# A change to a kernel

A Trainium2 kernel in Tile. Each change is traced through the code before it is run; then its result is given, and at the end why.

## The inputs

From the reference program:

~~~python
D_MODEL = 1024
BATCH = 1
SEQ = 256
DEPTH = 2
MEM_LEN = 256
LRU_WIDTH = D_MODEL // 2
LRU_BLOCKS = 8
LRU_BLOCK_DIM = LRU_WIDTH // LRU_BLOCKS
LRU_CONV = 4
LRU_C = 8.0
NSA_HEADS = 8
NSA_KV_HEADS = 2
HEAD_DIM = 64
CMP_LEN = 32
CMP_STRIDE = 16
CMP_HIDDEN = 128
SEL_BLOCK = 64
SEL_TOP = 16
WINDOW = 512
NSA_QBLOCK = 64
ROPE_THETA = 500000.0
ROT_DIM = HEAD_DIM // 4
SC_WIDTH = D_MODEL
SC_CONV = 3
XA_HEADS = 4
XA_HEAD_DIM = D_MODEL // XA_HEADS
N_GROUPS = 4
EXPERTS_PER_GROUP = 4
N_EXPERTS = N_GROUPS * EXPERTS_PER_GROUP
TOP_K = 2
D_EXPERT = D_MODEL // 2
EPS = 1e-6
NEG = -1e30
FORCE = 1e9
N_EVEN = (DEPTH + 1) // 2
N_ODD = DEPTH // 2
MIX_WIDTH = LRU_WIDTH + NSA_HEADS * HEAD_DIM
EVEN_SPLITS = (LRU_WIDTH, LRU_WIDTH, NSA_HEADS * HEAD_DIM) + (NSA_KV_HEADS * HEAD_DIM,) * 6 + (NSA_HEADS * 3,)
EVEN_PROJ = int(sum(EVEN_SPLITS))
EVEN_OFFSETS = tuple(int(o) for o in np.cumsum(EVEN_SPLITS)[:-1])
kernel_name = 'hybrid_rglru_nsa_shortconv_hmoe'
~~~

The reference program's inputs, by name, type and shape:

~~~text
x: float32 [1, 256, 1024]
mem: float32 [1, 256, 1024]
positions: int32 [1, 256]
norm_mix: float32 [2, 1024]
norm_xattn: float32 [2, 1024]
norm_mem: float32 [2, 1024]
norm_ffn: float32 [2, 1024]
norm_final: float32 [1024]
even_w_in: float32 [1, 1024, 2328]
even_w_out: float32 [1, 1024, 1024]
lru_conv_w: float32 [1, 4, 512]
lru_conv_b: float32 [1, 512]
lru_w_r: float32 [1, 8, 64, 64]
lru_b_r: float32 [1, 512]
lru_w_i: float32 [1, 8, 64, 64]
lru_b_i: float32 [1, 512]
lru_lambda: float32 [1, 512]
nsa_cmp_pos_k: float32 [1, 32, 64]
nsa_cmp_w1_k: float32 [1, 2048, 128]
nsa_cmp_w2_k: float32 [1, 128, 64]
nsa_cmp_pos_v: float32 [1, 32, 64]
nsa_cmp_w1_v: float32 [1, 2048, 128]
nsa_cmp_w2_v: float32 [1, 128, 64]
odd_w_in: float32 [1, 1024, 3072]
odd_conv_w: float32 [1, 3, 1024]
odd_w_out: float32 [1, 1024, 1024]
xa_wq: float32 [2, 1024, 1024]
xa_wk: float32 [2, 1024, 1024]
xa_wv: float32 [2, 1024, 1024]
xa_wo: float32 [2, 1024, 1024]
moe_w_group: float32 [2, 1024, 4]
moe_b_group: float32 [2, 4]
moe_w_expert: float32 [2, 1024, 16]
moe_b_expert: float32 [2, 16]
moe_w_gate: float32 [2, 16, 1024, 512]
moe_w_up: float32 [2, 16, 1024, 512]
moe_w_down: float32 [2, 16, 512, 1024]
~~~

## The kernel

This version passes the check below. Parts that the changes do not touch are left out, as marked.

~~~python
from contextlib import ExitStack, nullcontext
import numpy as np
import concourse.bass as bass
import concourse.tile as tile
from concourse import mybir
from concourse._compat import with_exitstack
F32 = mybir.dt.float32
F32R = mybir.dt.float32r
BF16 = mybir.dt.bfloat16
F16 = mybir.dt.float16
I32 = mybir.dt.int32
AF = mybir.ActivationFunctionType
ALU = mybir.AluOpType
AX = mybir.AxisListType
PSUM = bass.MemoryType.PSUM
D = 1024
T = 256
TT = 2
J = 8
NEG = -1e30
EPS = 1e-6
NE = 16
DE = 512
CAP = 64
NX = 7
SCALE = 1024.0
BREAK = 4
ROWS_PAIRS = 6
C_GELU = 0.7978845608028654
A_GELU = 0.044715
def bits(v, n):
    m, e = np.frexp(v)
    return float(np.ldexp(np.floor(np.ldexp(m, n)), int(e) - n))
def pieces(v, n, count):
    out = []
    for _ in range(count - 1):
        p = bits(v, n)
        out.append(p)
        v -= p
    out.append(float(np.float32(v)))
    return out
TWO_PI = pieces(6.283185307179586476925286766559, 10, 5)
INV_FREQ = [float(v) for v in (500000.0 ** (-np.arange(8) / 8.0)).astype(np.float32)]
@with_exitstack
def hybrid_trunk_kernel(ctx: ExitStack, tc: tile.TileContext, x, mem, positions, norm_mix, norm_xattn,
                        norm_mem, norm_ffn, norm_final, even_w_in, even_w_out, lru_conv_w, lru_conv_b,
                        lru_w_r, lru_b_r, lru_w_i, lru_b_i, lru_lambda, nsa_cmp_pos_k, nsa_cmp_w1_k,
                        nsa_cmp_w2_k, nsa_cmp_pos_v, nsa_cmp_w1_v, nsa_cmp_w2_v, odd_w_in, odd_conv_w,
                        odd_w_out, xa_wq, xa_wk, xa_wv, xa_wo, moe_w_group, moe_b_group, moe_w_expert,
                        moe_b_expert, moe_w_gate, moe_w_up, moe_w_down, out):
    nc = tc.nc
    V, S, P, G = nc.vector, nc.scalar, nc.tensor, nc.gpsimd
    const = ctx.enter_context(tc.tile_pool(name="const", bufs=1))
    act8 = ctx.enter_context(tc.tile_pool(name="act8", bufs=4))
    kvp = ctx.enter_context(tc.tile_pool(name="kvp", bufs=1))
    spl = ctx.enter_context(tc.tile_pool(name="spl", bufs=3))
    sm = ctx.enter_context(tc.tile_pool(name="sm", bufs=2))
    wpool = ctx.enter_context(tc.tile_pool(name="wpool", bufs=6))
    psum = {t: ctx.enter_context(tc.tile_pool(name="ps" + t, bufs=n, space=PSUM))
            for t, n in (("A", 3), ("B", 2), ("C", 2), ("O", 1))}
    mctx = ExitStack()
    mix = mctx.enter_context(tc.tile_pool(name="mix", bufs=1))
    def bank(tag, name="ps"):
        return psum[tag].tile([128, 512], F32, tag=tag, name=name + tag)
    def busy(w, src, n):
        ps = bank("O", "busy")
        for _ in range(n):
            P.matmul(ps[:, 0:src.free_size()], w, src, start=True, stop=True)
    def b8(name, dt=F32):
        return act8.tile([128, 2048], dt, tag="b8", name=name)
    def x8(shape, name, dt=F32):
        return extra.tile(shape, dt, tag="x", name=name)
    def first(n=4000):
        return tc.high_priority(offset=n)
    ones_b = const.tile([128, 128], BF16, name="ones_b")
    V.memset(ones_b, 1.0)
    busy(ones_b, ones_b[:, None, :].to_broadcast([128, 4, 128]), 16)
    h = const.tile([128, TT, D], F32, name="h")
    for tt in range(TT):
        nc.sync.dma_start(h[:, tt, :], x[0, tt * 128:(tt + 1) * 128, :])
    jp = mix.tile([128, 128], I32, name="jp")
    G.iota(jp, pattern=[[1, 128]], base=0, channel_multiplier=-1)
    ident = const.tile([128, 128], F32, name="ident")
    V.tensor_scalar(ident, jp, 0.0, None, op0=ALU.is_equal)
    ident_b = mix.tile([128, 128], BF16, name="ident_b")
    V.tensor_copy(ident_b, ident)
    caus_b = mix.tile([128, 128], BF16, name="caus_b")
    V.tensor_scalar(caus_b, jp, 0.0, NEG, op0=ALU.is_gt, op1=ALU.mult)
    upper_b = const.tile([128, 128], BF16, name="upper_b")
    V.tensor_scalar(upper_b, jp, 0.0, None, op0=ALU.is_gt)
    iota64 = const.tile([128, CAP], F32, name="iota64")
    G.iota(iota64, pattern=[[1, CAP]], base=1, channel_multiplier=0, allow_small_or_imprecise_dtypes=True)
    earlier = const.tile([128, 4, 4], F32, name="earlier")
    G.iota(earlier, pattern=[[1, 4], [-1, 4]], base=0, channel_multiplier=0, allow_small_or_imprecise_dtypes=True)
    V.tensor_scalar(earlier, earlier, 0.0, None, op0=ALU.is_gt)
    cm_i = mix.tile([128, TT, 15], F32, name="cm_i")
    G.iota(cm_i, pattern=[[128, TT], [-16, 15]], base=-31, channel_multiplier=1,
           allow_small_or_imprecise_dtypes=True)
    cm01 = mix.tile([128, TT, 15], F32, name="cm01")
    V.tensor_scalar(cm01, cm_i, 0.0, None, op0=ALU.is_ge)
    cmneg = mix.tile([128, TT, 15], F32, name="cmneg")
    V.tensor_scalar(cmneg, cm_i, 0.0, NEG, op0=ALU.is_lt, op1=ALU.mult)
    two_id = const.tile([128, 20], F32, name="two_id")
    V.tensor_add(two_id, ident[:, 0:20], ident[:, 64:84])
    mhalf = const.tile([128, 2], F32, name="mhalf")
    V.memset(mhalf, -0.5)
    side = const.tile([128, 2], F32, name="side")
    G.iota(side, pattern=[[127, 2]], base=-63, channel_multiplier=1, allow_small_or_imprecise_dtypes=True)
    V.tensor_scalar(side[:, 0:1], side[:, 0:1], 0.0, None, op0=ALU.is_le)
    V.tensor_scalar(side[:, 1:2], side[:, 1:2], 127.0, None, op0=ALU.is_gt)
    pnum = const.tile([128, 1], F32, name="pnum")
    G.iota(pnum, pattern=[[0, 1]], base=0, channel_multiplier=1, allow_small_or_imprecise_dtypes=True)
    dram = ctx.enter_context(tc.tile_pool(name="rows_of", bufs=1, space=bass.MemoryType.DRAM))
    Yd = [[dram.tile([2 * T, 512], F32, name=f"yd{l}{nh}") for nh in range(2)] for l in range(2)]
    def clear_rows():
        z = mix.tile([128, 512], F32, name="zero", tag="Pu", bufs=2)
        G.memset(z, 0.0)
        for l in range(2):
            for nh in range(2):
                for c in range(4):
                    nc.gpsimd.dma_start(Yd[l][nh][c * 128:(c + 1) * 128, :], z)
    gains = {}
    def load_gain(nm, src, l):
        t = const.tile([128, J], F32, name=f"{nm}{l}")
        nc.sync.dma_start(t, src[l].rearrange("(p j) -> p j", j=J))
        gains[nm, l] = t
    rows = mix.tile([88, 128], F32, name="rows")
# ... lines 128 to 141 left out
    def load_router(l):
        t = const.tile([128, J, 20], F32, name=f"wr{l}")
        nc.sync.dma_start(t[:, :, 0:4], moe_w_group[l].rearrange("(p j) e -> p j e", j=J))
        nc.sync.dma_start(t[:, :, 4:20], moe_w_expert[l].rearrange("(p j) e -> p j e", j=J))
        wr.append(t)
        b = const.tile([128, 20], F32, name=f"rb{l}")
        nc.sync.dma_start(b[:, 0:4], moe_b_group[l:l + 1, :].broadcast_to([128, 4]))
        nc.sync.dma_start(b[:, 4:20], moe_b_expert[l:l + 1, :].broadcast_to([128, 16]))
        rb.append(b)
        g = gains["ffn", l]
        G.tensor_mul(t, t, g[:, :, None].to_broadcast([128, J, 20]))
        G.tensor_scalar(g, g, 1.0 / SCALE, None, op0=ALU.mult)
    def square_sum(src, acc, eng):
        junk = (sm if eng == "S" else mix).tile([128, 512], BF16, name="junk" + eng, tag="junk" + eng, bufs=1)
        if eng == "S":
            S.activation(junk, src, AF.Square, accum_out=acc)
        else:
            V.scalar_tensor_tensor(junk, src, 1.0, src, op0=ALU.mult, op1=ALU.mult, accum_out=acc)
    def sumsq(src, engs="SV"):
        ss = sm.tile([128, 2, TT], F32, name="ss")
        for tt in range(TT):
            for half in range(2):
                square_sum(src[:, tt, half * 512:(half + 1) * 512], ss[:, half, tt:tt + 1], engs[half])
        return ss
    ss_of_h = []
    def h_add(tt, half, ps, ss=None):
        hs = h[:, tt, half * 512:(half + 1) * 512]
        V.tensor_add(hs, hs, ps)
        if ss is not None:
            square_sum(hs, ss[:, half, tt:tt + 1], "S")
    def new_ss():
        ss = sm.tile([128, 2, TT], F32, name="ss2")
        ss_of_h.append(ss)
        return ss
    def rstd_of(ss):
        ms = sm.tile([128, TT], F32, name="ms")
        V.tensor_add(ms, ss[:, 0, :], ss[:, 1, :])
        V.tensor_scalar(ms, ms, 1.0 / D, EPS, op0=ALU.mult, op1=ALU.add)
        rs = sm.tile([128, TT], F32, name="rs")
        G.tensor_tensor(rs, ms, mhalf, op=ALU.pow)
        return rs
    def halves(t):
        return [t[:, tt, :] for tt in range(TT)]
    def norm_T(src, ss, g, name, xs, tags="BC"):
        rs = rstd_of(ss)
        V.tensor_scalar(xs[0], src[:, 0, :], rs[:, 0:1], None, op0=ALU.mult)
        S.activation(xs[1], src[:, 1, :], AF.Copy, scale=rs[:, 1:2])
        hi = b8(name + "h", F32R).rearrange("p (j t) -> p j t", j=J)
        lo = b8(name + "l", F32R).rearrange("p (j t) -> p j t", j=J)
        s4 = [t.rearrange("p (a j) -> p a j", j=J) for t in xs]
        for jp2 in range(J // 2):
            ps = bank(tags[jp2 % len(tags)], "n").rearrange("p (j t) -> p j t", j=2)
# ... lines 194 to 202 left out
    def wtile(shape, name="w"):
        return wpool.tile(shape, F32, tag="w", name=name)
    def load_cols(w2d, c0, n, jlo, jn):
        t = wtile([128, jn, n])
        nc.sync.dma_start(t, w2d.rearrange("(p j) n -> p j n", j=J)[:, jlo:jlo + jn, c0:c0 + n])
        return t
    def load_blk(w2d, c0, n, klo, kn):
        t = wtile([128, kn, n])
        nc.sync.dma_start(t, w2d.rearrange("(k p) n -> p k n", p=128)[:, klo:klo + kn, c0:c0 + n])
        return t
    def split(t):
        a, n = t.shape[1], t.shape[2]
        hi = spl.tile([128, a, n], F32R, tag="hi", name="hi")
        lo = spl.tile([128, a, n], F32R, tag="lo", name="lo")
        S.copy(hi, t)
        V.tensor_sub(lo, t, hi.bitcast(F32))
        return hi, lo
    def unit_splits(t):
        n = t.shape[2]
        per = 1024 // n
        out = []
        for s0 in range(0, t.shape[1], per):
            hi, lo = split(t[:, s0:s0 + per, :])
            out += [(hi[:, jj], lo[:, jj]) for jj in range(per)]
        return out
    def proj_T(loads, xh, xl, ps):
        for load, k0 in loads:
            parts = unit_splits(load())
            for tt in range(TT):
                sl = slice(tt * 128, (tt + 1) * 128)
                for jj, (hi, lo) in enumerate(parts):
                    k = k0 + jj
                    P.matmul(ps[tt], xh[:, k, sl], hi, start=(k == 0), stop=False)
                    P.matmul(ps[tt], xh[:, k, sl], lo, start=False, stop=False)
                    P.matmul(ps[tt], xl[:, k, sl], hi, start=False, stop=(k == J - 1))
            yield
    def proj_F(loads, xh, xl, ps):
        for load, k0 in loads:
# ... lines 241 to 243 left out
            per = 1024 // t.shape[2]
            groups = [range(len(parts))] if k0 + len(parts) == J else [range(i, i + per) for i in range(0, len(parts), per)]
            for js in groups:
                for b in range(nf // 2):
                    for low in range(2):
                        for f in (2 * b, 2 * b + 1):
                            o, fs = ps[b][:, f % 2, :], slice(f * 128, (f + 1) * 128)
                            for jj in js:
                                (hi, lo), k = parts[jj], k0 + jj
                                if low:
                                    P.matmul(o, lo[:, fs], xh[:, k, :], start=False, stop=(k == J - 1),
                                             skip_group_check=True)
                                else:
                                    P.matmul(o, hi[:, fs], xh[:, k, :], start=(k == 0 and f % 2 == 0), stop=False,
                                             skip_group_check=True)
                                    P.matmul(o, hi[:, fs], xl[:, k, :], start=False, stop=False,
                                             skip_group_check=True)
            yield
    def col_loads(w2d, c0, n=512):
        if n == 256:
            return [(lambda: load_cols(w2d, c0, n, 0, 8), 0)]
        return [(lambda j0=j0: load_cols(w2d, c0, n, j0, 4), j0) for j0 in (0, 4)]
    def blk_loads(w2d, c0):
        return [(lambda k0=k0: load_blk(w2d, c0, 512, k0, 4), k0) for k0 in (0, 4)]
    def gen_F(w2d, c0, n, xh, xl, use):
        ps = [bank("A", "F").rearrange("p (f t) -> p f t", f=2) for _ in range(n // 256)]
        for last, _ in enumerate(proj_F(col_loads(w2d, c0, n), xh, xl, ps)):
            if last == (0 if n == 256 else 1):
                for i, b in enumerate(ps):
                    use(i, b)
            yield
    def gen_T(loads, xh, xl, use):
        ps = [bank("A", "T") for _ in range(TT)]
        for last, _ in enumerate(proj_T(loads, xh, xl, ps)):
            if last == 1:
                for tt in range(TT):
                    use(tt, ps[tt])
            yield
    def run(gen, n=10 ** 6):
        for _ in range(n):
            if next(gen, 0) == 0:
                return
    kv_tiles = {}
    def gen_kv(l):
        m = kvp.tile([128, 2048], F32, tag="VM", name=f"mem{l}").rearrange("p (t d) -> p t d", t=TT)
        for tt in range(TT):
            nc.sync.dma_start(m[:, tt, :], mem[0, tt * 128:(tt + 1) * 128, :])
        mh, ml = norm_T(m, sumsq(m, "SS" if l else "SV"), gains["mem", l], f"m{l}", halves(m), tags="BC" if l else "A")
        yield
        KT = kvp.tile([128, J, T], F32, tag="KT", name="KT")
        for half in range(2):
            def use(i, b):
                S.copy(KT[:, half * 4 + 2 * i:half * 4 + 2 * i + 2, :], b)
            yield from gen_F(xa_wk[l], half * 512, 512, mh, ml, use)
        VM = kvp.tile([128, TT, D], F32, tag="VM", name="VM")
        kv_tiles[l] = KT, VM
        for half in range(2):
            def use(tt, b):
                S.copy(VM[:, tt, half * 512:(half + 1) * 512], b)
            yield from gen_T(col_loads(xa_wv[l], half * 512), mh, ml, use)
    def out_proj(loads_of, xh, xl):
        ss = new_ss()
        for half in range(2):
            def use(tt, b):
                h_add(tt, half, b, ss)
            run(gen_T(loads_of(half), xh, xl, use))
    def cross_attn(l, kv, n_before, n_mid):
        run(kv, n_before)
        with first():
            xh, xl = norm_T(h, ss_of_h[-1], gains["xat", l], "xa", halves(x8([128, TT, D], "xs")))
        qT = x8([128, J, T], "qT")
        for half in range(2):
            def use(i, b):
                S.copy(qT[:, half * 4 + 2 * i:half * 4 + 2 * i + 2, :], b)
            run(gen_F(xa_wq[l], half * 512, 512, xh, xl, use))
        run(kv, n_mid)
        KT, VM = kv_tiles[l]
        Pt = x8([128, TT, 4, T], "Pt")
        PT = x8([128, 2, 4, T], "PT")
# ... lines 323 to 325 left out
        def score(u):
            tt, hp = units[u]
            s = sco[u] = bank("B", "s").rearrange("p (h m) -> p h m", h=2)
            for hh in range(2):
                hd = 2 * hp + hh
                for k in range(2):
                    P.matmul(s[:, hh, :], qT[:, 2 * hd + k, tt * 128:(tt + 1) * 128], KT[:, 2 * hd + k, :],
                             start=(k == 0), stop=(k == 1))
        with first():
            score(0)
            score(1)
            for u, (tt, hp) in enumerate(units):
                s = sco.pop(u)
                mx = sm.tile([128, 2], F32, name="xmx")
                V.tensor_reduce(mx, s, axis=AX.X, op=ALU.max)
                nm = sm.tile([128, 2], F32, name="xnm")
                V.tensor_scalar(nm, mx, -scale, None, op0=ALU.mult)
                su = sm.tile([128, 2], F32, name="xsu")
# ... lines 344 to 346 left out
                rc = sm.tile([128, 2], F32, name="xrc")
# ... lines 348 to 370 left out
    def route(mp, l, hT, rs, between):
        lg_ps = bank("C", "lg")[:, 0:T]
        lgT = mp.tile([128, T], F32, name="lgT", tag="s2", bufs=3)
# ... lines 374 to 383 left out
        for tt in range(TT):
            P.matmul(lp[:, tt, :], lgT[:, tt * 128:(tt + 1) * 128], two_id, start=True, stop=True)
        busy(ident, lgT, 6)
        def small(name, *shape):
            return sm.tile([128] + list(shape), F32, name=name, bufs=1)
        NG = 5 * TT
        lo = small("lo", NG, 4)
# ... lines 391 to 394 left out
        scratch = mp.tile([128, 512], F32, name="scratch", tag="s2", bufs=3)
        above, ties = (scratch[:, i * 160:(i + 1) * 160].rearrange("p (g e f) -> p g e f", e=4, f=4) for i in (0, 1))
        V.tensor_tensor(ties, a, b, op=ALU.is_equal)
        V.tensor_mul(ties, ties, earlier[:, None, :, :].to_broadcast([128, NG, 4, 4]))
        V.tensor_tensor(above, a, b, op=ALU.is_gt)
        V.tensor_add(above, above, ties)
        rank = small("rank", NG, 4)
        V.tensor_reduce(rank, above, axis=AX.X, op=ALU.add)
# ... lines 403 to 405 left out
        def experts(x):
            return x.rearrange("p (t g) e -> p t g e", t=TT)[:, :, 1:5, :]
        def group_of(x):
            return x.rearrange("p (t g) e -> p t g e", t=TT)[:, :, 0, :]
        shape = [128, TT, 4, 4]
        gsel = group_of(one)[:, :, :, None].to_broadcast(shape)
        selb = sm.tile([128, TT, NE], BF16, name="selb", bufs=1)
        V.tensor_tensor(selb.rearrange("p t (g e) -> p t g e", g=4), experts(s12), gsel, op=ALU.mult)
        cps = bank("C", "cnt")[:, 0:48].rearrange("p (a e) -> p a e", a=3)
        P.matmul(cps[:, 0, :], upper_b, selb[:, 0, :], start=True, stop=True)
        P.matmul(cps[:, 1, :], ones_b, selb[:, 0, :], start=True, stop=False)
        P.matmul(cps[:, 1, :], upper_b, selb[:, 1, :], start=False, stop=True)
        P.matmul(cps[:, 2, :], ones_b, selb[:, 0, :], start=True, stop=False)
        P.matmul(cps[:, 2, :], ones_b, selb[:, 1, :], start=False, stop=True)
        posm = small("posm", TT, NE)
        V.scalar_tensor_tensor(posm, cps[:, 0:2, :], 1.0, selb, op0=ALU.add, op1=ALU.mult)
        m1, m2 = small("m1", NG), small("m2", NG)
        V.tensor_reduce(m1, lo, axis=AX.X, op=ALU.max)
# ... lines 424 to 436 left out
        wa, wb = small("wa", NG), small("wb", NG)
        V.tensor_scalar(wa, m2, 1.0, None, op0=ALU.add)
        V.reciprocal(wa, wa)
        w5 = wa.rearrange("p (t g) -> p t g", t=TT)
        G.tensor_mul(w5, w5, gs[:, :, None].to_broadcast([128, TT, 5]))
        G.tensor_mul(wb, wa, m2)
        first_w = small("first_w", NG, 4)
        G.tensor_mul(first_w, one, wa[:, :, None].to_broadcast([128, NG, 4]))
        G.tensor_mul(two, two, wb[:, :, None].to_broadcast([128, NG, 4]))
        G.tensor_add(two, two, first_w)
        gate = small("gate", TT, NE)
        G.tensor_tensor(gate.rearrange("p t (g e) -> p t g e", g=4), experts(two), gsel, op=ALU.mult)
        vals = sm.tile([128, TT, NE, 5], BF16, name="vals", bufs=1)
        left = small("left", TT, NE)
        G.tensor_copy(vals[:, :, :, 0], gate)
        G.tensor_sub(left, gate, vals[:, :, :, 0])
        G.tensor_copy(vals[:, :, :, 1], left)
        G.tensor_sub(vals[:, :, :, 2], left, vals[:, :, :, 1])
        G.tensor_copy(vals[:, :, :, 3], pnum[:, :, None].to_broadcast([128, TT, NE]))
        for tt in range(TT):
            G.tensor_scalar(vals[:, tt, :, 4].rearrange("p (g e) -> p g e", g=4), rank[:, tt * 5 + 1:tt * 5 + 5, :],
                            2.0, float(tt - 8), op0=ALU.mult, op1=ALU.add)
        cmax = small("cmax", 1)
        V.tensor_reduce(cmax, cps[:, 2, :], axis=AX.X, op=ALU.max)
        over = sm.tile([128, 1], I32, name="over", bufs=1)
        V.tensor_scalar(over, cmax, float(-CAP), None, op0=ALU.add)
        return gate, vals, posm, over
    def dispatch(mp, l, xs, gate, vals, posm, e0, n, by_rows):
        Pm = mp.tile([128, TT, n, CAP], F16, name="Pm", tag="s2", bufs=3)
        PG = None if by_rows else mp.tile([128, TT, n, CAP], F32, name="PG", tag="s2", bufs=3)
        for tt in range(TT):
            V.tensor_tensor(Pm[:, tt], iota64[:, None, :].to_broadcast([128, n, CAP]),
                            posm[:, tt, e0:e0 + n, None].to_broadcast([128, n, CAP]), op=ALU.is_equal)
            if not by_rows:
                G.tensor_tensor(PG[:, tt], Pm[:, tt],
                                gate[:, tt, e0:e0 + n, None].to_broadcast([128, n, CAP]), op=ALU.mult)
        N = n * CAP
        Xg = [mp.tile([128, J, 128], F32, name="XgT", tag="XgT", bufs=2) for _ in range(n // 2)]
        per = 512 // N
        def gather(lo, hi):
            banks = {}
            for j0 in range(lo, hi, per):
                ps = bank("B", "g").rearrange("p (j s) -> p j s", j=per)
                for jj in range(per):
                    i = 0
                    for tt in range(TT):
                        for part in xs:
                            P.matmul(ps[:, jj, :], part[:, tt, :, j0 + jj],
                                     Pm[:, tt].rearrange("p e s -> p (e s)"), start=(i == 0), stop=(i == 3))
                            i += 1
                banks[j0] = ps
            for pi in range(n // 2):
                for j in range(lo, hi):
                    src, g = banks[j // per * per][:, j % per, pi * 128:(pi + 1) * 128], gains["ffn", l][:, j:j + 1]
                    if j % 2:
                        S.activation(Xg[pi][:, j, :], src, AF.Copy, scale=g)
                    else:
                        V.tensor_scalar(Xg[pi][:, j, :], src, g, None, op0=ALU.mult)
        pairs = [[X] for X in Xg]
        def rest():
            for pi in range(n // 2):
                if by_rows:
                    vp = bank("C", "pt")[:, 0:10]
                    for tt in range(TT):
                        P.matmul(vp, Pm[:, tt, 2 * pi:2 * pi + 2, :].rearrange("p e s -> p (e s)"),
                                 vals[:, tt, e0 + 2 * pi:e0 + 2 * pi + 2, :].rearrange("p e c -> p (e c)"),
                                 start=(tt == 0), stop=(tt == TT - 1))
                    v2 = sm.tile([128, 2, 5], F32, name="v2")
                    V.tensor_tensor(v2, vp.rearrange("p (e c) -> p e c", e=2),
                                    side[:, :, None].to_broadcast([128, 2, 5]), op=ALU.mult)
                    V.tensor_add(v2[:, 0, :], v2[:, 0, :], v2[:, 1, :])
                    gsl = sm.tile([128, 1], F32, name="gslr", bufs=3)
                    V.tensor_reduce(gsl, v2[:, 0, 0:3], axis=AX.X, op=ALU.add)
                    row = sm.tile([128, 1], I32, name="row", bufs=3)
                    V.scalar_tensor_tensor(v2[:, 1, 0:1], v2[:, 0, 4:5], 128.0, v2[:, 0, 3:4], op0=ALU.mult, op1=ALU.add)
                    V.tensor_scalar(row, v2[:, 1, 0:1], 1024.0, None, op0=ALU.add)
                    pairs[pi] += [row, gsl]
                    continue
                PT = mp.tile([128, T], F32R, name="PT", bufs=1)
                gsl = mp.tile([128, 1], F32, name="gsl", bufs=3)
                pj = sm.tile([128, T], BF16, name="pj", tag="junkS", bufs=1)
                ptp = bank("C", "pt")[:, 0:T]
                for tt in range(TT):
                    P.transpose(ptp[:, tt * 128:(tt + 1) * 128],
                                PG[:, tt, 2 * pi:2 * pi + 2, :].rearrange("p e s -> p (e s)"), ident)
                V.tensor_scalar(PT, ptp, 0.0, None, op0=ALU.is_gt)
                S.activation(pj, ptp, AF.Copy, accum_out=gsl)
                pairs[pi] += [PT, gsl]
        gather(0, J)
        return pairs, rest
    DOWN = [(0, D, 0, 2), (0, D, 2, 2)]
    DOWN_LAST = [(0, 512, 0, 4), (512, 512, 0, 2), (512, 512, 2, 2)]
    DOWN_ROWS = [(c0, 512, j, 1) for c0 in (0, 512) for j in range(4)]
    def pair_chunks(l, e0, step, down):
        parts = []
        for w3 in (moe_w_gate[l], moe_w_up[l]):
            parts.append([([step, DE], w3[e0 + i].rearrange("(p j) f -> p j f", j=J)[:, j0:j0 + step, :])
                          for j0 in range(0, J, step) for i in range(2)])
        w3 = [moe_w_down[l][e0 + i].rearrange("(p j) n -> p j n", j=4) for i in range(2)]
        parts.append([([jn, cn], w3[i][:, j0:j0 + jn, c0:c0 + cn]) for c0, cn, j0, jn in down for i in range(2)])
        return parts
    def chunks_in_turn(l):
        for e in range(0, NE, 2):
            yield from sum(pair_chunks(l, e, 1, DOWN_ROWS), [])
    def chunks_ahead(l):
        down = []
        for n in range(NE // 2):
            gate, up, next_down = pair_chunks(l, 2 * n, 4, DOWN_LAST if n == NE // 2 - 1 else DOWN)
            yield from down + gate + up if n == BREAK else gate + down + up
            down = next_down
        yield from down
    class Stream:
        def __init__(self, chunks, ring):
            self.chunks, self.ring, self.n, self.ready = list(chunks), ring, 0, []
            for _ in ring:
                self.load()
        def load(self):
            if self.n == len(self.chunks):
                return
            (rows_, cols), src = self.chunks[self.n]
            left, whole = len(self.chunks) - self.n, len(self.chunks) % len(self.ring)
            slot = self.ring[-left if left <= whole else self.n % len(self.ring)]
            self.n += 1
            n = rows_ // len(slot)
            views = []
            for i, (pool, tag) in enumerate(slot):
                t = pool.tile([128, n, cols], F32, tag=tag, name="we")
                nc.sync.dma_start(t, src[:, i * n:(i + 1) * n, :])
                views += [t[:, k, :] for k in range(n)]
            self.ready.append(views)
        def take(self, n):
            out, self.ready = self.ready[:n], self.ready[n:]
            return out
        def used(self, n):
            for _ in range(n):
                self.load()
    class Direct:
        def __init__(self, chunks, pool):
            self.chunks, self.pool = chunks, pool
        def take(self, n):
            t = self.pool.tile([128, n, 1, 512], F32, tag="XgT", name="wov", bufs=2)
            for i in range(n):
                G.dma_start(t[:, i], next(self.chunks)[1])
            return [[t[:, i, 0, :]] for i in range(n)]
        def used(self, n):
            pass
    def expert_pair(mp, l, stream, pair, step, cuts, by_rows, ss=None, rest=None):
        XgT = pair[0]
        acc = {}
        for nm in "gu":
            acc[nm] = bank("A", "e" + nm)
            for j0 in range(0, J, step):
                with first() if rest else nullcontext():
                    ws = stream.take(2)
                    for jj in range(step):
                        j = j0 + jj
                        for i in range(2):
                            P.matmul(acc[nm][i * 64:(i + 1) * 64, :], XgT[:, j, i * 64:(i + 1) * 64], ws[i][jj],
                                     start=(j == 0), stop=(j == J - 1))
                    stream.used(2)
                    if rest:
                        rest()
                        rest = None
                if nm == "g" and j0 + step in (J // 2, J):
                    yield
        PT, gsl = pair[1:]
        hs = mp.tile([128, DE], F32, name="hs", tag="s2", bufs=3)
        S.activation(hs, acc["g"], AF.Tanh, scale=0.5)
        V.scalar_tensor_tensor(hs, hs, 1.0, acc["g"], op0=ALU.add, op1=ALU.mult)
        V.scalar_tensor_tensor(hs, hs, 0.5, acc["u"], op0=ALU.mult, op1=ALU.mult)
        yield
        hp = bank("C", "h").rearrange("p (j s) -> p j s", j=4)
        h4 = hs.rearrange("p (f j) -> p f j", j=4)
        for j in range(4):
            P.transpose(hp[:, j, :], h4[:, :, j], ident)
        hT = mp.tile([128, 4, 128], F32, name="hT", tag="s2", bufs=3)
        S.copy(hT, hp)
        yield
        py = [bank("A", "ey"), bank("O", "ey")]
        def down(nh, j, i, w):
            P.matmul(py[nh][i * 64:(i + 1) * 64, :], hT[:, j, i * 64:(i + 1) * 64], w,
                     start=(j == 0), stop=(j == 3))
        def back_by_rows(nh):
            y = mp.tile([128, 512], F32, name="y", tag="s2", bufs=3)
            if nh:
                V.tensor_scalar(y, py[nh], gsl, None, op0=ALU.mult)
            else:
                S.activation(y, py[nh], AF.Copy, scale=gsl)
            G.indirect_dma_start(out=Yd[l][nh], out_offset=bass.IndirectOffsetOnAxis(ap=PT[:, 0:1], axis=0), in_=y,
                                 in_offset=None, bounds_check=2 * T - 1, oob_is_err=False)
        def back(nh):
            if by_rows:
                return back_by_rows(nh)
            yh, yl = (mp.tile([128, 512], F32R, name=nm, tag="s2", bufs=3) if ss is None else
                      spl.tile([128, 512], F32R, name=nm, tag=t) for nm, t in (("yh", "hi"), ("yl", "lo")))
            S.activation(yh, py[nh], AF.Copy, scale=gsl)
            V.scalar_tensor_tensor(yl, py[nh], gsl, yh.bitcast(F32), op0=ALU.mult, op1=ALU.subtract)
            for tt in range(TT):
                po = bank("B", "po")
                ts_ = slice(tt * 128, (tt + 1) * 128)
                P.matmul(po, PT[:, ts_], yh, start=True, stop=False)
                P.matmul(po, PT[:, ts_], yl, start=False, stop=True)
                h_add(tt, nh, po, ss)
        for c0, cn, j0, jn in cuts:
            ws = stream.take(2)
            halves = range(c0 // 512, (c0 + cn) // 512)
            for jj in range(jn):
                for nh in halves:
                    for i in range(2):
                        down(nh, j0 + jj, i, ws[i][jj][:, nh * 512 - c0:nh * 512 - c0 + 512])
            stream.used(2)
# ... lines 648 to 650 left out
    def moe(l, ring, fill=None, n_fill=0):
        with ExitStack() as mctx:
            mp = mctx.enter_context(tc.tile_pool(name=f"moe{l}", bufs=1, reuse_waits="tile"))
# ... lines 654 to 656 left out
            with first():
                rs = rstd_of(ss_of_h[-1])
                hT = [mp.tile([128, J // 2, T], F32, name="hTr", tag="XgT", bufs=2) for _ in range(2)]
                s4 = h.rearrange("p t (a j) -> p t a j", j=J)
                for jp2 in range(J // 2):
                    ps = bank("BC"[jp2 % 2], "n").rearrange("p (j t) -> p j t", j=2)
                    for jj in range(2):
                        for tt in range(TT):
                            P.transpose(ps[:, jj, tt * 128:(tt + 1) * 128], s4[:, tt, :, 2 * jp2 + jj], ident)
                    (S.copy if jp2 % 2 else V.tensor_copy)(hT[jp2 // 2][:, jp2 % 2 * 2:jp2 % 2 * 2 + 2, :], ps)
                xsb = act8.tile([128, 2, TT, D], F16, tag="b8", name="xs")
                xsh, xsl = xsb[:, 0], xsb[:, 1]
                rsx = sm.tile([128, TT], F32, name="rsx")
                V.tensor_scalar(rsx, rs, SCALE, None, op0=ALU.mult)
                V.tensor_scalar(xsh[:, 0, :], h[:, 0, :], rsx[:, 0:1], None, op0=ALU.mult)
                S.activation(xsh[:, 1, :], h[:, 1, :], AF.Copy, scale=rsx[:, 1:2])
                def low_part():
                    V.scalar_tensor_tensor(xsl[:, 0, :], h[:, 0, :], rsx[:, 0:1], xsh[:, 0, :],
                                           op0=ALU.mult, op1=ALU.subtract)
                    for c in (slice(0, 512), slice(512, D)):
                        t = mp.tile([128, 512], F32, name="xt", tag="XgT", bufs=2)
                        S.activation(t, h[:, 1, c], AF.Copy, scale=rsx[:, 1:2])
                        G.tensor_sub(xsl[:, 1, c], t, xsh[:, 1, c])
                xs = [xsb[:, i].rearrange("p t (a j) -> p t a j", j=J) for i in range(2)]
                gate, vals, posm, over = route(mp, l, hT, rs, low_part)
                posm2 = sm.tile([128, TT, NE], F32, name="posm2", bufs=1)
                G.tensor_copy(posm2, posm)
            def overflow():
                n_over = nc.values_load(over[0:1, 0:1])
                with tc.If(n_over > 0):
                    with tc.For_i(0, 3, 1):
                        V.tensor_scalar(posm2, posm2, float(-CAP), None, op0=ALU.add)
                        rest = Direct(chunks_in_turn(l), mp)
                        for e in range(0, NE, 2):
                            pairs, last_part = dispatch(mp, l, xs, gate, vals, posm2, e, 2, True)
                            last_part()
                            run(expert_pair(mp, l, rest, pairs[0], 1, DOWN_ROWS, True))
            def add_rows():
                for r in range(2):
                    yr = x8([128, TT, D], "yr")
                    for tt in range(TT):
                        for nh in range(2):
                            nc.gpsimd.dma_start(yr[:, tt, nh * 512:(nh + 1) * 512],
                                                Yd[l][nh][r * T + tt * 128:r * T + (tt + 1) * 128, :])
                    for tt in range(TT):
                        V.tensor_add(h[:, tt, :], h[:, tt, :], yr[:, tt, :])
            def experts():
                for n in range(NE // 2):
                    with first() if n == 0 else nullcontext():
                        (pair,), last_part = dispatch(mp, l, xs, gate, vals, posm, 2 * n, 2, n < ROWS_PAIRS)
                        if n:
                            last_part()
                    last = n == NE // 2 - 1
                    if last:
                        add_rows()
                    yield expert_pair(mp, l, stream, pair, 4, DOWN_LAST if last else DOWN, n < ROWS_PAIRS,
                                      new_ss() if last else None, None if n else last_part)
            pairs = experts()
            cur = next(pairs)
            run(cur, 3)
            for n in range(1, NE // 2):
                if n == BREAK:
                    run(cur)
                    overflow()
                    cur = next(pairs)
                    run(cur, 3)
                    continue
                nxt = next(pairs)
                run(nxt, 1)
                run(cur, 1)
                run(nxt, 1)
                run(cur)
                run(nxt, 1)
                cur = nxt
            run(cur)
    def even_mixer(kv_fill):
        w = even_w_in[0]
        load_gain("mix", norm_mix, 0)
        xh, xl = norm_T(h, sumsq(h), gains["mix", 0], "x",
                        halves(kvp.tile([128, TT, D], F32, tag="KT", name="xs")))
        Xp = mix.tile([128, 2, 2, 128], F32, name="Xp")
        def use_kc(i, ps):
            for kv in range(2):
                for g in range(2):
                    for par in range(2):
                        (V.tensor_copy if par else S.copy)(Xp[par * 64:(par + 1) * 64, kv, g, :],
                                                           ps[g * 64:(g + 1) * 64, kv, par::2])
        run(gen_F(w, 1536, 256, xh, xl, use_kc))
        wgl = mix.tile([128, J, 24], F32, name="wgl")
        nc.sync.dma_start(wgl, w.rearrange("(p j) n -> p j n", j=J)[:, :, 2304:2328])
        load_rows()
        pos_i = mix.tile([128, TT], I32, name="pos_i")
        nc.sync.dma_start(pos_i, positions[0].rearrange("(t p) -> p t", p=128))
        w2 = {}
        for nm, src in (("k", nsa_cmp_w2_k), ("v", nsa_cmp_w2_v)):
            t = mix.tile([128, 64], F32, name=f"w2{nm}")
            nc.sync.dma_start(t, src[0])
            w2[nm] = t
        kv_tm = mix.tile([128, TT, 512], F32, name="kv_tm")
        run(gen_T(col_loads(w, 1792), xh, xl, lambda tt, b: S.copy(kv_tm[:, tt, :], b)))
        glh = mix.tile([128, J, 24], F32R, name="glh")
        gll = mix.tile([128, J, 24], F32R, name="gll")
# ... lines 759 to 765 left out
        glT = mix.tile([24, T], F32, name="glT")
# ... lines 767 to 770 left out
        for src in (nsa_cmp_w1_k, nsa_cmp_w1_v):
            t = wtile([128, 16, 128])
            nc.sync.dma_start(t, src[0].rearrange("(c p) n -> p c n", p=128))
            w1t.append(t)
        rp = bank("B", "rp")[:, 0:88]
        P.transpose(rp, rows, ident[0:88, 0:88])
        V.tensor_copy(RT, rp)
        pf = mix.tile([128, TT], F32, name="pf", bufs=1)
        V.tensor_copy(pf, pos_i)
        def t16(name):
            return mix.tile([128, TT, 8], F32, name=name, bufs=1)
# ... lines 782 to 786 left out
        def rint(o, i, sc):
            V.tensor_scalar(o, i, sc, magic, op0=ALU.mult, op1=ALU.add)
            V.tensor_scalar(o, o, -magic, None, op0=ALU.add)
# ... lines 790 to 792 left out
        def red(kk, f):
            V.scalar_tensor_tensor(r, kk, -f, r, op0=ALU.mult, op1=ALU.add)
# ... lines 795 to 812 left out
        q_tm = mix.tile([128, TT, 512], F32, name="q_tm", tag="qtm")
        def use_q(tt, b):
            S.copy(q_tm[:, tt, :].rearrange("p (hh g d) -> p g hh d", g=2, hh=4),
                   b.rearrange("p (g hh d) -> p g hh d", g=2, hh=4))
        run(gen_T(col_loads(w, 1024), xh, xl, use_q))
        kcT = mix.tile([128, 15], F32, name="kcT")
        vc = mix.tile([15, 2, 64], F32, name="vc")
        for kv in range(2):
            Xq = mix.tile([128, 16, 2, 15], F32, name="Xq", tag="Pu", bufs=2)
# ... lines 822 to 831 left out
            hcT = mix.tile([128, 30], F32, name="hcT")
            t1 = mix.tile([128, 30], F32, name="ht1")
# ... lines 834 to 840 left out
            for g in range(2):
                if kv == 0:
                    P.matmul(o2[g * 64:(g + 1) * 64, 0:15], w2["k"], hcT[:, g * 15:(g + 1) * 15],
                             start=True, stop=True)
                else:
                    P.matmul(o2[0:15, g * 64:(g + 1) * 64], hcT[:, g * 15:(g + 1) * 15], w2["v"],
                             start=True, stop=True)
            if kv == 0:
                V.tensor_copy(kcT, o2[:, 0:15])
            else:
                V.tensor_copy(vc, o2[0:15, 0:128].rearrange("p (g d) -> p g d", g=2))
        qr = mix.tile([128, TT, 512], F32, name="qr", tag="qr")
        G.tensor_copy(qr.rearrange("p t (h d) -> p (t h) d", d=64)[:, :, 16:],
                      q_tm.rearrange("p t (h d) -> p (t h) d", d=64)[:, :, 16:])
        rt = [mix.tile([128, 8, 8], F32, name=f"rt{i}", bufs=1) for i in range(4)]
        def rope(srcs, dsts, tt, n):
            a, b = srcs
            shp = [128, n, 8]
            c_b = cs[:, tt, None, :].to_broadcast(shp)
            s_b = sn[:, tt, None, :].to_broadcast(shp)
            tl = [t[:, 0:n, :] for t in rt]
            V.tensor_mul(tl[0], a, c_b)
            V.tensor_mul(tl[1], b, s_b)
            V.tensor_mul(tl[2], b, c_b)
            V.tensor_mul(tl[3], a, s_b)
            V.tensor_sub(dsts[0], tl[0], tl[1])
            V.tensor_add(dsts[1], tl[2], tl[3])
        qnT = mix.tile([128, 4, T], F32, name="qnT")
        qrT = mix.tile([128, 4, T], F32, name="qrT")
        kT = mix.tile([128, 2, T], F32, name="kT")
# ... lines 871 to 887 left out
        gates = mix.tile([128, TT, 8, 3], F32, name="gates")
# ... lines 889 to 894 left out
        xlr = mix.tile([128, 4, T + 3], F32, name="xlr", tag="xlr")
# ... lines 896 to 898 left out
        on = mix.tile([128, 4, T], F32, name="on")
        for tt in range(TT):
            ts_ = slice(tt * 128, (tt + 1) * 128)
            O4 = bank("O", "O").rearrange("p (h t) -> p h t", h=4)
            Pc = mix.tile([128, 2, 4, 15], F32, name="Pc")
            for g in range(2):
                s = bank("B", "s")[:, 0:60].rearrange("p (h n) -> p h n", h=4)
                for hh in range(4):
                    P.matmul(s[:, hh, :], qnT[g * 64:(g + 1) * 64, hh, ts_], kcT[g * 64:(g + 1) * 64, :],
                             start=True, stop=True)
                V.tensor_add(Pc[:, g], s, cmneg[:, tt, None, :].to_broadcast([128, 4, 15]))
            Pc8 = Pc.rearrange("p g h n -> p (g h) n")
            mx = mix.tile([128, 8], F32, name="cmx", bufs=2)
# ... lines 912 to 914 left out
            su = mix.tile([128, 8], F32, name="csu", bufs=2)
# ... lines 916 to 920 left out
            for g in range(2):
# ... lines 922 to 924 left out
                PcT = mix.tile([15, 4, 128], F32, name="PcT", tag="PTu", bufs=2)
                S.copy(PcT, pt)
                P.matmul(O4[g * 64:(g + 1) * 64], vc[:, g, :], PcT, start=True, stop=False, skip_group_check=True)
            nh = 4 if tt == 0 else 2
            N = 128 * (tt + 1)
            units = [(br, h0) for br in range(2) for h0 in range(0, 4, nh)]
            for ui, (br, h0) in enumerate(units):
                Pu = mix.tile([128, 2, nh, N], F32, name="Pu", tag="Pu", bufs=2)
                ss = [bank("B", "s").rearrange("p (h n) -> p h n", h=nh) for _ in range(2)]
                for g in range(2):
                    P.matmul(ss[g][:, :, N - 128:N], ident_b, caus_b[:, None, :].to_broadcast([128, nh, 128]),
                             start=True, stop=False, skip_group_check=True)
                for hh in range(nh):
                    for g in range(2):
                        P.matmul(ss[g][:, hh, :], qrT[g * 64:(g + 1) * 64, h0 + hh, ts_],
                                 kT[g * 64:(g + 1) * 64, br, 0:N], start=False, stop=(hh == nh - 1),
                                 skip_group_check=True)
                mx = mix.tile([128, 2, nh], F32, name="smx", tag="smx", bufs=2)
                for g in range(2):
                    V.tensor_reduce(mx[:, g, :], ss[g], axis=AX.X, op=ALU.max)
                nm = mix.tile([128, 2, nh], F32, name="snm", tag="snm", bufs=2)
                V.tensor_scalar(nm, mx, -sc, None, op0=ALU.mult)
                su = mix.tile([128, 2, nh], F32, name="ssu", tag="ssu", bufs=2)
# ... lines 948 to 954 left out
                for g in range(2):
# ... lines 956 to 960 left out
                    PT = mix.tile([128, tt + 1, nh, 128], F32, name="PTu", tag="PTu", bufs=2)
                    (S.copy if g else V.tensor_copy)(PT, pt)
                    for kb in range(tt + 1):
                        P.matmul(O4[g * 64:(g + 1) * 64, h0:h0 + nh, :],
                                 kv_tm[:, kb, br * 256 + 128 + g * 64:br * 256 + 192 + g * 64], PT[:, kb],
                                 start=False, stop=(br == 1 and h0 + nh == 4 and kb == tt), skip_group_check=True)
            S.copy(on[:, :, ts_], O4)
        lam = RT[:, 28:32]
        def t4(name):
            return mix.tile([128, 4], F32, name=name, bufs=1)
# ... lines 971 to 975 left out
        G.tensor_tensor(y, ee, y, op=ALU.pow)
# ... lines 977 to 990 left out
        hb = mix.tile([128, 8], F32, name="hb", bufs=1)
        V.tensor_scalar(hb, RT[:, 20:28], 0.5, None, op0=ALU.mult)
        bd = {}
        for nm, src in (("r", lru_w_r), ("i", lru_w_i)):
            t = mix.tile([128, 4, 128], F32, name=f"bd{nm}")
# ... lines 996 to 1001 left out
        gel = mix.tile([128, 4, T], F32, name="gel")
        run(gen_F(w, 512, 512, xh, xl, lambda i, b: S.copy(gel[:, 2 * i:2 * i + 2, :], b)))
        xc = mix.tile([128, 4, T], F32, name="xc", tag="qr")
        tr = mix.tile([128, 4, T], F32, name="tr")
        ti = mix.tile([128, 4, T], F32, name="ti")
        rc = mix.tile([128, 4, T], F32, name="rc", tag="qtm")
        tg = mix.tile([128, 4, T], F32, name="tg", tag="xlr")
# ... lines 1009 to 1013 left out
        for b in range(4):
            ps = bank("A", "lg").rearrange("p (f t) -> p f t", f=2)
            for i, nm in enumerate("ri"):
                P.matmul(ps[:, i, :], bd[nm][:, b, :], xc[:, b, :], start=True, stop=True)
            for i, dst in enumerate((tr, ti)):
                S.activation(dst[:, b, :], ps[:, i, :], AF.Tanh, bias=hb[:, 4 * i + b:4 * i + b + 1], scale=0.5)
# ... lines 1020 to 1025 left out
        G.tensor_scalar(tg, tg, A_GELU, 1.0, op0=ALU.mult, op1=ALU.add)
        G.tensor_mul(tg, tg, gel)
        S.activation(tg, tg, AF.Tanh, scale=C_GELU)
        G.tensor_scalar(tg, tg, 1.0, None, op0=ALU.add)
# ... lines 1030 to 1043 left out
        def loads(half):
            c0 = half * 512
            def attn_rows():
                b = wtile([128, 4, 512])
                for g in range(2):
                    nc.sync.dma_start(b[g * 64:(g + 1) * 64], even_w_out[0, 512 + g * 256:768 + g * 256, c0:c0 + 512]
                                      .rearrange("(k d) n -> d k n", d=64))
                return b
            return [(lambda: load_blk(even_w_out[0], c0, 512, 0, 4), 0), (attn_rows, 4)]
        out_proj(loads, yh, yl)
    def odd_mixer(kv, n_before):
        w = odd_w_in[0]
        busy(ident, h[:, 0, 512:768], 8)
        with first():
            xh, xl = norm_T(h, ss_of_h[-1], gains["mix", 1], "x",
                            [spl.tile([128, D], F32, name="xs", tag=t) for t in ("hi", "lo")])
# ... lines 1060 to 1077 left out
            def use_b(i, ps):
                y2 = yc[:, 2 * i:2 * i + 2, :]
                fs = slice(4 * half + 2 * i, 4 * half + 2 * i + 2)
                V.tensor_mul(y2, y2, ps)
                S.copy(yh[:, fs, :], y2)
                V.tensor_sub(yl[:, fs, :], y2, yh[:, fs, :].bitcast(F32))
            run(gen_F(w, c0, 512, xh, xl, use_b))
        out_proj(lambda half: blk_loads(odd_w_out[0], half * 512), yh, yl)
    RT = const.tile([128, 88], F32, name="RT")
# ... lines 1087 to 1089 left out
    extra = ctx.enter_context(tc.tile_pool(name="extra", bufs=NX, reuse_waits="tile"))
# ... lines 1091 to 1094 left out
    x, b = [[(extra, "x")]], [[(act8, "b8")]]
    ring = (x * (NX - 3) + b + [[(kvp, "KT")]] + x * 2 + [[(kvp, "VM")]] + x + b * 2 + [[(wpool, "w")]] * 6
            + [[(spl, "hi"), (spl, "lo")]] * 3)
    moe(0, ring)
# ... lines 1099 to 1107 left out
    gf = extra.tile([128, D], F32, name="gf", tag="x")
# ... lines 1109 to 1111 left out
    for n, (half, tt, sl) in enumerate(quarters):
        (V if n == 3 else G).tensor_mul(hg[tt][:, sl], h[:, tt, sl], gf[:, sl])
    rs = rstd_of(ss_of_h[-1])
    for half, tt, sl in quarters:
        if half:
            S.activation(hg[tt][:, sl], hg[tt][:, sl], AF.Copy, scale=rs[:, tt:tt + 1])
        else:
            V.tensor_scalar(hg[tt][:, sl], hg[tt][:, sl], rs[:, tt:tt + 1], None, op0=ALU.mult)
        nc.sync.dma_start(out[0, tt * 128:(tt + 1) * 128, sl], hg[tt][:, sl])
_INS = ['x', 'mem', 'positions', 'norm_mix', 'norm_xattn', 'norm_mem', 'norm_ffn', 'norm_final', 'even_w_in',
# ... lines 1122 to 1125 left out
_OUTS = [((1, 256, 1024), 'float32')]
def kernel(**inputs):
# ... lines 1128 to 1131 left out
    for name in _INS:
        a = np.ascontiguousarray(inputs[name])
        arrays[f"in_{name}_dram"] = a
        args.append(nc.dram_tensor(f"in_{name}_dram", a.shape, mybir.dt.from_np(a.dtype), kind="ExternalInput").ap())
    for i, (shape, dtype) in enumerate(_OUTS):
        dt = mybir.dt.from_np(np.dtype(dtype))
        args.append(nc.dram_tensor(f"out_{i}_dram", shape, dt, kind="ExternalOutput").ap())
# ... lines 1139 to 1143 left out
~~~

## The check

Each version is built for the chip and then run in the instruction-level simulator with its race detector on. The run must end, and the outputs must be finite and agree with the reference within bounds. A version can fail by a data race, a semaphore race, a deadlock, NaN or inf, wrong values, a read of memory that it has not written, or a refusal by the build. The simulator fills memory that was never written with NaN and refuses most reads of bytes that still belong to an earlier tile. Tile gives a tile its slot at its first write; tiles of one tag take their slots in the order in which the code first writes them, while other ready work may be reordered; a deadlock over slots is found when the kernel is built.

## Change 1, to the kernel above

~~~diff
--- before.py
+++ after.py
@@ -22,7 +22,7 @@
 NE = 16
 DE = 512
 CAP = 64
-NX = 7
+NX = 6
 SCALE = 1024.0
 BREAK = 4
 ROWS_PAIRS = 6
@@ -461,7 +461,7 @@
         over = sm.tile([128, 1], I32, name="over", bufs=1)
         V.tensor_scalar(over, cmax, float(-CAP), None, op0=ALU.add)
         return gate, vals, posm, over
-    def dispatch(mp, l, xs, gate, vals, posm, e0, n, by_rows):
+    def dispatch(mp, l, xs, gate, vals, posm, e0, n, by_rows, x_tag="XgT"):
         Pm = mp.tile([128, TT, n, CAP], F16, name="Pm", tag="s2", bufs=3)
         PG = None if by_rows else mp.tile([128, TT, n, CAP], F32, name="PG", tag="s2", bufs=3)
         for tt in range(TT):
@@ -471,7 +471,7 @@
                 G.tensor_tensor(PG[:, tt], Pm[:, tt],
                                 gate[:, tt, e0:e0 + n, None].to_broadcast([128, n, CAP]), op=ALU.mult)
         N = n * CAP
-        Xg = [mp.tile([128, J, 128], F32, name="XgT", tag="XgT", bufs=2) for _ in range(n // 2)]
+        Xg = [mp.tile([128, J, 128], F32, name="XgT", tag=x_tag, bufs=2 if x_tag == "XgT" else 1) for _ in range(n // 2)]
         per = 512 // N
         def gather(lo, hi):
             banks = {}
@@ -505,9 +505,9 @@
                     V.tensor_tensor(v2, vp.rearrange("p (e c) -> p e c", e=2),
                                     side[:, :, None].to_broadcast([128, 2, 5]), op=ALU.mult)
                     V.tensor_add(v2[:, 0, :], v2[:, 0, :], v2[:, 1, :])
-                    gsl = sm.tile([128, 1], F32, name="gslr", bufs=3)
+                    gsl = sm.tile([128, 1], F32, name="gslr", tag="gsl" + x_tag, bufs=3)
                     V.tensor_reduce(gsl, v2[:, 0, 0:3], axis=AX.X, op=ALU.add)
-                    row = sm.tile([128, 1], I32, name="row", bufs=3)
+                    row = sm.tile([128, 1], I32, name="row", tag="row" + x_tag, bufs=3)
                     V.scalar_tensor_tensor(v2[:, 1, 0:1], v2[:, 0, 4:5], 128.0, v2[:, 0, 3:4], op0=ALU.mult, op1=ALU.add)
                     V.tensor_scalar(row, v2[:, 1, 0:1], 1024.0, None, op0=ALU.add)
                     pairs[pi] += [row, gsl]
@@ -574,10 +574,12 @@
         def __init__(self, chunks, pool):
             self.chunks, self.pool = chunks, pool
         def take(self, n):
-            t = self.pool.tile([128, n, 1, 512], F32, tag="XgT", name="wov", bufs=2)
-            for i in range(n):
-                G.dma_start(t[:, i], next(self.chunks)[1])
-            return [[t[:, i, 0, :]] for i in range(n)]
+            out = []
+            for _ in range(n):
+                t = self.pool.tile([128, 1, 512], F32, tag="y", name="wov", bufs=2)
+                G.dma_start(t, next(self.chunks)[1])
+                out.append([t[:, 0, :]])
+            return out
         def used(self, n):
             pass
     def expert_pair(mp, l, stream, pair, step, cuts, by_rows, ss=None, rest=None):
@@ -617,7 +619,7 @@
             P.matmul(py[nh][i * 64:(i + 1) * 64, :], hT[:, j, i * 64:(i + 1) * 64], w,
                      start=(j == 0), stop=(j == 3))
         def back_by_rows(nh):
-            y = mp.tile([128, 512], F32, name="y", tag="s2", bufs=3)
+            y = mp.tile([128, 512], F32, name="y", bufs=2)
             if nh:
                 V.tensor_scalar(y, py[nh], gsl, None, op0=ALU.mult)
             else:
@@ -688,7 +690,7 @@
                         V.tensor_scalar(posm2, posm2, float(-CAP), None, op0=ALU.add)
                         rest = Direct(chunks_in_turn(l), mp)
                         for e in range(0, NE, 2):
-                            pairs, last_part = dispatch(mp, l, xs, gate, vals, posm2, e, 2, True)
+                            pairs, last_part = dispatch(mp, l, xs, gate, vals, posm2, e, 2, True, "XgO")
                             last_part()
                             run(expert_pair(mp, l, rest, pairs[0], 1, DOWN_ROWS, True))
             def add_rows():
@@ -716,9 +718,10 @@
             run(cur, 3)
             for n in range(1, NE // 2):
                 if n == BREAK:
+                    nxt = next(pairs)
                     run(cur)
                     overflow()
-                    cur = next(pairs)
+                    cur = nxt
                     run(cur, 3)
                     continue
                 nxt = next(pairs)
~~~

### Trace

**Step 1. The hunks in order.**
- `NX = 6`: pool `extra`, tag `x`, goes from 7 to 6 slots of 8192 B per partition. The ring `x * (NX - 3) + ...` loses one entry.
- `dispatch(..., x_tag="XgT")`: Xg takes tag XgT (2 slots) or XgO (1 slot).
- `gsl` and `row` in `sm` get tags `gsl`/`row` + x_tag, 3 slots each.
- `Direct.take`: n tiles [128,1,512] of tag `y`, 2 slots, replace one XgT tile.
- `back_by_rows`: `y` moves from `s2` to tag `y`.
- Overflow's dispatch passes "XgO".
- At BREAK, `nxt = next(pairs)` moves ahead of `run(cur)` and `overflow()`.

**Step 2. Ring arithmetic.** Does the shorter ring still match the tags? The x entries are 3 + 2 + 1 = 6, equal to the slots. The length is 3+1+1+2+1+1+2+6+3 = 20, formerly 21. Chunks: seven pairs of 4+4+4, one of 4+4+6, 98 in all. `whole` = 98 % 20 = 18, formerly 14. Chunks 0 to 79 make four full rounds; chunk 80 has left = 18 and takes `ring[-18]`, index 2. The tail is 80 x, 81 b, 82 KT, 83 and 84 x, 85 VM, 86 x, 87-88 b, 89-94 w, 95-97 spl. The final six lie on w,w,w,spl,spl,spl, as in the old ring, so the spl meeting with the last pair's `yh`/`yl` is unaltered.

**Step 3. Can the skewed tail deadlock?** Chunk 82 goes to KT, last held by chunk 64, yet is issued when chunk 62 has been used. Its DMA waits for the reads of 64. Chunks 63 to 79 were issued on sync before 82, so nothing PE needs to reach 64 sits behind that wait. The general case is the same: each tail entry replaces one already issued. `slot = self.ring[-left if left <= whole else self.n % len(self.ring)]` therefore leads to a finite wait.

**Step 4. Is there an x slot for `yr`?** `add_rows()` runs at `next(pairs)` for n = 7. Taken by then: gate and up of pairs 0-6, 56 chunks, and down of pairs 0-5, 24 chunks, 80 in all. Since 80 + 20 exceeds 98, every chunk has been issued. Unread x chunks are 80, 83, 84, 86, four slots of six. The two `yr` tiles fit in the two others, whose chunks have earlier readers. No wait on pair 7's own chunks arises.

**Step 5. x before the MoE.** cross_attn shows four x tiles: xs, qT, Pt, PT. Six slots hold them. The ring's opening three x entries are two spare plus one released. Uses in the left-out parts of odd_mixer and the second `moe` call cannot be checked; no guess is made.

**Step 6. Moving pair 4's dispatch.** At n = 4, cur is pair 3 after three yields, with `hs` written. Does early dispatch steal a slot? The s2 order becomes hs(3), Pm(4), hT(3): three slots, and Pm(4) is read only by the gather and by `last_part()`, both before the If. This is the order of the ordinary branch. XgT holds pairs 3 and 4: two slots. B banks: `per` = 4, so two gathers, both evacuated into Xg; C's `vp` is read into v2.

Weight order: `down + gate + up if n == BREAK`. `next(pairs)` only creates the expert_pair generator, so `stream.take` is not called early. `run(cur)` takes down(3), then `run(cur, 3)` takes gate and up of 4. The order holds.

**Step 7. Pair 4's data across the overflow.** Its XgT, row and gsl live until after the If. Does the loop overwrite them? The loop's Xg is XgO, its weights are tag y, and its scalars are `gslXgO`/`rowXgO`. It takes no XgT tile. That was the hazard, since the old `Direct` used XgT; `tag="gsl" + x_tag` closes it for the scalars too. v2 is shared, but pair 4's v2 is dead once row and gsl are formed.

**Step 8. Overflow body by hand.** First trip, e = 0: gather fills XgO; gate j0 = 0 takes two y tiles. The source is [128,1,512] (step 1), matching `t`; `ws[i][0]` is [128,512]. At j0 = 1 both y slots are reused after the matmuls that read them, which Tile orders. Middle: DOWN_ROWS chunks are [1,512], and the slice `nh * 512 - c0` gives 0:512 for either half. The place of `back` is left out; wherever it comes, its `y` waits for a wov already read, and the next wov in its slot waits for the scatter. Both DMAs issue from GpSimd, the scatter earlier, and a DMA waits at the issuing sequencer; the scatter's wait is on V or S writing y, which needs no later G DMA. Last, e = 14: XgO waits for pair 12's up matmuls, which precede it. Single-buffering closes no cycle.

**Step 9. Completion of DMAs.** A y slot written by a load, read by PE, then written by S and read by a scatter needs completion waits. The Trainium skill's DMA page says the same queue does not order two DMAs and the full semaphore count does; Tile emits those waits through the slot release. The scatter to Yd and `add_rows` stay tracked by the DRAM tiles, unchanged.

**Step 10. Space.** Removed: 8192 B. Added: XgO 8 × 128 × 4 = 4096, y 2 × 2048 = 4096, and two extra sm tags × 3 × 32 = 192. Net +192 B.
The total: act8 32768, kvp 16384, spl 24576, wpool 49152, extra 49152; mp s2 6144 + XgT 8192 + XgO 4096 + y 4096 + PT 1024 + gsl 96 = 23648; printed const about 11808. That is 207488. Printed sm comes to about 4300, making about 211800 against about 212,800 (the Trainium skill's SBUF page puts about 208 KiB as usable). Some sm tiles in route are left out, so a few hundred bytes remain open; the printed lines do not exceed the limit.

**Step 11. Legality.** wov is an SBUF DMA target and PE's moving operand, fp32, as before. `y` is written by V/S from PSUM and read by DMA. No GpSimd operand moved to PSUM. The local `out` list in `take` shadows only within that method. All Xg uses n = 2, one tile, so XgO with 1 slot suffices.

**Step 12. Forecast.** No fault follows from the printed lines. The riskiest new access is pair 4's XgT, row and gsl held across the overflow loop; the "XgO" argument with `tag="row" + x_tag` and y-tagged weights closes it. Remaining doubt: 192 B in a tight SBUF, and x uses in left-out lines. The version should pass.

Verdict before the run: it passes the check (chance of passing: 75 in 100).

### Result

The version passed the check. It also gave the right result on a Trainium2 chip.

## Why change 1 passed

A near version deadlocked:

~~~text
DeadlockException: Deadlock detected!
Tile vals_8035 (needed by I-8041, InstTensorCopy from kernel.py::455) is waiting for a slot of tag 'vals' (without tag= or offset=, a tile's tag is its name) of pool 'sm' (bufs=1); all of that tag's slots are held by vals_2759.
Tile gslr_3532 (needed by I-3466, BassTileConditionalBlock from kernel.py::688) is waiting for a slot of tag 'gslr' (without tag= or offset=, a tile's tag is its name) of pool 'sm' (bufs=3); only 1 of that tag's slots is held (by gslr_3411), but this control-flow block can't start until as many are free as its body uses.
[cut]
~~~

From that version to this one:

~~~diff
--- before.py
+++ after.py
@@ -506,7 +506,7 @@
                                     side[:, :, None].to_broadcast([128, 2, 5]), op=ALU.mult)
                     V.tensor_add(v2[:, 0, :], v2[:, 0, :], v2[:, 1, :])
-                    gsl = sm.tile([128, 1], F32, name="gslr", bufs=3)
+                    gsl = sm.tile([128, 1], F32, name="gslr", tag="gsl" + x_tag, bufs=3)
                     V.tensor_reduce(gsl, v2[:, 0, 0:3], axis=AX.X, op=ALU.add)
-                    row = sm.tile([128, 1], I32, name="row", bufs=3)
+                    row = sm.tile([128, 1], I32, name="row", tag="row" + x_tag, bufs=3)
                     V.scalar_tensor_tensor(v2[:, 1, 0:1], v2[:, 0, 4:5], 128.0, v2[:, 0, 3:4], op0=ALU.mult, op1=ALU.add)
                     V.tensor_scalar(row, v2[:, 1, 0:1], 1024.0, None, op0=ALU.add)
~~~

The easiest place to break is `nxt = next(pairs)` ahead of `overflow()`. Pair 4's `row` and `gsl` are then written before the `tc.If` block, but their readers, in `back_by_rows`, come after it. The deciding rule comes from the message: a control-flow block "can't start until as many are free as its body uses". In the near version the body's eight dispatches drew on the same `gslr` tag of three slots. One was held by gslr_3411, likely pair 4's, and that holder is likely released only by work behind the block, so the block waited for ever. The vals_8035 wait is likely a later consequence.

Here `tag="gsl" + x_tag` and `tag="row" + x_tag`, with "XgO" passed only by the overflow's dispatch, give the body tags of its own. None of those slots is held when the block starts.

The same rule is met for the body's other tags. Its gathered input is in XgO and its weights and scatter rows are in `y`, so pair 4's XgT tile takes nothing from it. By then `run(cur)` has finished pair 3, and pair 4's Pm and v2 have been read, so `s2` and `v2` can come free.

The trace in hindsight. The outcome was right, and step 7 named the deciding line, `tag="gsl" + x_tag`, but for the wrong danger. Its question "Does the loop overwrite them?" looks for a danger that is not there, and "That was the hazard" is right that sharing the XgT tag is dangerous but wrong about what the sharing does. A held slot is not overwritten. The block cannot start while a slot that its body counts on is held, and the near run was a deadlock, not corruption. Steps 3, 6 and 8 looked for deadlock in the ring, pair order and single buffering, but none tested block entry.

Recounted, these hold: 98 chunks, ring 20, `whole` 18, four unread x chunks, net +192 B, 207488 B. Step 5 and the sm sum in step 10 rested partly on left-out lines. The result settles both doubts for this build: space sufficed and the x uses fitted.

To carry over. When a tile is made to live across a Tile conditional block, list every pool tag that the block's body allocates. Check that no tile released only after the block holds one of the slots that the body needs free at entry.
